# Filler matmuls on the tensor engine before its longer waits

A Trainium2 kernel in raw Bass, reviewed for correctness before it was run.

## The reference

~~~python
import math
import jax, jax.numpy as jnp
from jax import lax
import numpy as np
D_MODEL = 1024
BATCH = 1
SEQ = 256
DEPTH = 2
CHUNK = 64
D_MIX = D_MODEL
D_POOL = D_MIX // 2
POOL_WINDOWS = (2, 4, 8, 16)
N_POOL_GROUPS = len(POOL_WINDOWS)
POOL_GROUP = D_POOL // N_POOL_GROUPS
D_MLSTM = D_MIX - D_POOL
N_MLSTM_HEADS = 4
MLSTM_HEAD_DIM = D_MLSTM // N_MLSTM_HEADS
CONV_WIDTH = 4
D_IN = D_POOL + 4 * D_MLSTM + 2 * N_MLSTM_HEADS
D_FF_DENSE = ((8 * D_MODEL // 3 + 127) // 128) * 128
N_EXPERTS = 8
TOP_K = 2
D_FF_EXPERT = 7 * D_MODEL // 2
N_DENSE_LAYERS = (DEPTH + 1) // 2
N_MOE_LAYERS = DEPTH // 2
ALPHA = (2 * DEPTH) ** 0.25
BETA = (8 * DEPTH) ** -0.25
LN_EPS = 1e-5
kernel_name = "hybrid_pool_mlstm_moe_deepnorm"
def layer_norm(x, g, b):
    xf = x.astype(jnp.float32)
    mu = jnp.mean(xf, axis=-1, keepdims=True)
    xc = xf - mu
    var = jnp.mean(xc * xc, axis=-1, keepdims=True)
    return (xc * lax.rsqrt(var + LN_EPS) * g.astype(jnp.float32) + b.astype(jnp.float32)).astype(x.dtype)
def pool_mixer(u, w_maps, scale):
    bsz, s, _ = u.shape
    uf = u.astype(jnp.float32)
    P = jnp.concatenate([jnp.zeros_like(uf[:, :1]), jnp.cumsum(uf, axis=1)], axis=1)
    t = jnp.arange(s)
    outs = []
    for g, w in enumerate(POOL_WINDOWS):
        sl = slice(g * POOL_GROUP, (g + 1) * POOL_GROUP)
        Pg = P[:, :, sl]
        lead = jnp.pad(Pg[:, : s + 1 - w], ((0, 0), (w - 1, 0), (0, 0)))
        count = jnp.minimum(t + 1, w).astype(jnp.float32)[None, :, None]
        outs.append((Pg[:, 1:] - lead) / count - uf[:, :, sl])
    d = jnp.stack(outs, axis=2)
    y = jnp.einsum('bsgc,gcd->bsgd', d, w_maps.astype(jnp.float32)).reshape(bsz, s, D_POOL)
    return (y * scale.astype(jnp.float32)).astype(u.dtype)
def causal_conv_silu(u, w, b):
    K = w.shape[0]
    s = u.shape[1]
    up = jnp.pad(u, ((0, 0), (K - 1, 0), (0, 0)))
    y = up[:, 0:s] * w[0]
    for j in range(1, K):
        y = y + up[:, j:j + s] * w[j]
    return jax.nn.silu(y + b)
def mlstm_chunkwise(q, k, v, i_pre, f_pre):
    bsz, s, H, Dh = q.shape
    nc, L = s // CHUNK, CHUNK
    def chunks(a):
        return a.astype(jnp.float32).reshape(bsz, nc, L, H, Dh).transpose(0, 3, 1, 2, 4)
    def chunks_g(a):
        return a.astype(jnp.float32).reshape(bsz, nc, L, H).transpose(0, 3, 1, 2)
    qc = chunks(q)
    kc = chunks(k) * (Dh ** -0.5)
    vc = chunks(v)
    ig = chunks_g(i_pre)
    logf = jax.nn.log_sigmoid(chunks_g(f_pre))
    b = jnp.cumsum(logf, axis=-1)
    g = b[..., -1]
    a = g[..., None] - b + ig
    m_loc = jnp.max(a, axis=-1)
    wa = jnp.exp(a - m_loc[..., None])
    C_loc = jnp.einsum('bhclv,bhclk->bhcvk', wa[..., None] * vc, kc)
    n_loc = jnp.einsum('bhcl,bhclk->bhck', wa, kc)
    def step(carry, inp):
        C, n, m = carry
        g_c, m_l, C_l, n_l = inp
        m_new = jnp.maximum(g_c + m, m_l)
        s_old = jnp.exp(g_c + m - m_new)
        s_loc = jnp.exp(m_l - m_new)
        C_new = s_old[..., None, None] * C + s_loc[..., None, None] * C_l
        n_new = s_old[..., None] * n + s_loc[..., None] * n_l
        return (C_new, n_new, m_new), (C, n, m)
    init = (jnp.zeros((bsz, H, Dh, Dh), jnp.float32), jnp.zeros((bsz, H, Dh), jnp.float32),
            jnp.zeros((bsz, H), jnp.float32))
    xs = (jnp.moveaxis(g, 2, 0), jnp.moveaxis(m_loc, 2, 0), jnp.moveaxis(C_loc, 2, 0), jnp.moveaxis(n_loc, 2, 0))
    _, (C_prev, n_prev, m_prev) = lax.scan(step, init, xs)
    C_prev = jnp.moveaxis(C_prev, 0, 2)
    n_prev = jnp.moveaxis(n_prev, 0, 2)
    m_prev = jnp.moveaxis(m_prev, 0, 2)
    Dlog = b[..., :, None] - b[..., None, :] + ig[..., None, :]
    causal = jnp.tril(jnp.ones((L, L), dtype=bool))
    Dlog = jnp.where(causal, Dlog, -jnp.inf)
    inter = b + m_prev[..., None]
    m_t = jnp.maximum(jnp.max(Dlog, axis=-1), inter)
    W = jnp.exp(Dlog - m_t[..., None]) * jnp.einsum('bhctk,bhcsk->bhcts', qc, kc)
    s_inter = jnp.exp(inter - m_t)
    num = jnp.einsum('bhcts,bhcsv->bhctv', W, vc) + s_inter[..., None] * jnp.einsum('bhcvk,bhctk->bhctv', C_prev, qc)
    den = jnp.sum(W, axis=-1) + s_inter * jnp.einsum('bhck,bhctk->bhct', n_prev, qc)
    h = num / jnp.maximum(jnp.abs(den), jnp.exp(-m_t))[..., None]
    return h.transpose(0, 2, 3, 1, 4).reshape(bsz, s, H, Dh)
def hybrid_mixer(x, w_in, b_gates, conv_w, conv_b, pool_w, pool_scale, mlstm_g, w_out):
    bsz, s, _ = x.shape
    H, Dh = N_MLSTM_HEADS, MLSTM_HEAD_DIM
    z = x @ w_in
    o0 = D_POOL
    u_pool = z[..., :o0]
    qk = z[..., o0:o0 + 2 * D_MLSTM]
    v = z[..., o0 + 2 * D_MLSTM:o0 + 3 * D_MLSTM]
    o_pre = z[..., o0 + 3 * D_MLSTM:o0 + 4 * D_MLSTM]
    gates = z[..., o0 + 4 * D_MLSTM:] + b_gates
    y_pool = pool_mixer(u_pool, pool_w, pool_scale)
    qk = causal_conv_silu(qk, conv_w, conv_b)
    q = qk[..., :D_MLSTM].reshape(bsz, s, H, Dh)
    k = qk[..., D_MLSTM:].reshape(bsz, s, H, Dh)
    h = mlstm_chunkwise(q, k, v.reshape(bsz, s, H, Dh), gates[..., :H], gates[..., H:])
    mu = jnp.mean(h, axis=-1, keepdims=True)
    hc = h - mu
    h = hc * lax.rsqrt(jnp.mean(hc * hc, axis=-1, keepdims=True) + LN_EPS)
    h = h.reshape(bsz, s, D_MLSTM) * mlstm_g.astype(jnp.float32)
    y_m = (jax.nn.sigmoid(o_pre.astype(jnp.float32)) * h).astype(x.dtype)
    return jnp.concatenate([y_pool, y_m], axis=-1) @ w_out
def swiglu(x, wg, wu, wd):
    return (jax.nn.silu(x @ wg) * (x @ wu)) @ wd
def moe_swiglu(x, w_router, b_router, wg, wu, wd):
    logits = (x @ w_router).astype(jnp.float32) + b_router.astype(jnp.float32)
    top_v, top_i = lax.top_k(logits, TOP_K)
    top_w = jax.nn.softmax(top_v, axis=-1)
    combine = jnp.sum(jax.nn.one_hot(top_i, N_EXPERTS, dtype=jnp.float32) * top_w[..., None], axis=-2)
    combine = combine.astype(x.dtype)
    out = jnp.zeros_like(x)
    for e in range(N_EXPERTS):
        out = out + combine[..., e:e + 1] * swiglu(x, wg[e], wu[e], wd[e])
    return out
def setup_inputs(seed: int = 0) -> dict:
    key = jax.random.key(seed)
    ks = jax.random.split(key, 24)
    f32 = jnp.float32
    H = N_MLSTM_HEADS
    nrm = lambda k, shape, scale: jax.random.normal(k, shape, f32) * scale
    x = nrm(ks[0], (BATCH, SEQ, D_MODEL), 1.0)
    w_in = nrm(ks[1], (DEPTH, D_MODEL, D_IN), D_MODEL ** -0.5)
    gate_bias0 = jnp.concatenate([jnp.zeros((H,), f32), jnp.linspace(3.0, 6.0, H, dtype=f32)])
    b_gates = gate_bias0[None, :] + nrm(ks[2], (DEPTH, 2 * H), 0.1)
    conv_w = nrm(ks[3], (DEPTH, CONV_WIDTH, 2 * D_MLSTM), CONV_WIDTH ** -0.5)
    conv_b = nrm(ks[4], (DEPTH, 2 * D_MLSTM), 0.02)
    pool_w = nrm(ks[5], (DEPTH, N_POOL_GROUPS, POOL_GROUP, POOL_GROUP), POOL_GROUP ** -0.5)
    pool_scale = 1.0 + nrm(ks[6], (DEPTH, D_POOL), 0.1)
    mlstm_g = 1.0 + nrm(ks[7], (DEPTH, D_MLSTM), 0.1)
    w_out = nrm(ks[8], (DEPTH, D_MIX, D_MODEL), BETA * D_MIX ** -0.5)
    ln1_g = 1.0 + nrm(ks[9], (DEPTH, D_MODEL), 0.05)
    ln1_b = nrm(ks[10], (DEPTH, D_MODEL), 0.02)
    ln2_g = 1.0 + nrm(ks[11], (DEPTH, D_MODEL), 0.05)
    ln2_b = nrm(ks[12], (DEPTH, D_MODEL), 0.02)
    wg_dense = nrm(ks[13], (N_DENSE_LAYERS, D_MODEL, D_FF_DENSE), D_MODEL ** -0.5)
    wu_dense = nrm(ks[14], (N_DENSE_LAYERS, D_MODEL, D_FF_DENSE), D_MODEL ** -0.5)
    wd_dense = nrm(ks[15], (N_DENSE_LAYERS, D_FF_DENSE, D_MODEL), BETA * D_FF_DENSE ** -0.5)
    w_router = nrm(ks[16], (N_MOE_LAYERS, D_MODEL, N_EXPERTS), D_MODEL ** -0.5)
    b_router = nrm(ks[17], (N_MOE_LAYERS, N_EXPERTS), 0.01)
    wg_exp = nrm(ks[18], (N_MOE_LAYERS, N_EXPERTS, D_MODEL, D_FF_EXPERT), D_MODEL ** -0.5)
    wu_exp = nrm(ks[19], (N_MOE_LAYERS, N_EXPERTS, D_MODEL, D_FF_EXPERT), D_MODEL ** -0.5)
    wd_exp = nrm(ks[20], (N_MOE_LAYERS, N_EXPERTS, D_FF_EXPERT, D_MODEL), BETA * D_FF_EXPERT ** -0.5)
    return {"x": x, "w_in": w_in, "b_gates": b_gates, "conv_w": conv_w, "conv_b": conv_b,
            "pool_w": pool_w, "pool_scale": pool_scale, "mlstm_g": mlstm_g, "w_out": w_out,
            "ln1_g": ln1_g, "ln1_b": ln1_b, "ln2_g": ln2_g, "ln2_b": ln2_b,
            "wg_dense": wg_dense, "wu_dense": wu_dense, "wd_dense": wd_dense,
            "w_router": w_router, "b_router": b_router,
            "wg_exp": wg_exp, "wu_exp": wu_exp, "wd_exp": wd_exp}
def reference(x, w_in, b_gates, conv_w, conv_b, pool_w, pool_scale, mlstm_g, w_out,
              ln1_g, ln1_b, ln2_g, ln2_b, wg_dense, wu_dense, wd_dense,
              w_router, b_router, wg_exp, wu_exp, wd_exp):
    for l in range(DEPTH):
        mix = hybrid_mixer(x, w_in[l], b_gates[l], conv_w[l], conv_b[l], pool_w[l],
                           pool_scale[l], mlstm_g[l], w_out[l])
        h = layer_norm(ALPHA * x + mix, ln1_g[l], ln1_b[l])
        j = l // 2
        if l % 2 == 0:
            f = swiglu(h, wg_dense[j], wu_dense[j], wd_dense[j])
        else:
            f = moe_swiglu(h, w_router[j], b_router[j], wg_exp[j], wu_exp[j], wd_exp[j])
        x = layer_norm(ALPHA * h + f, ln2_g[l], ln2_b[l])
    return x
_drawn_inputs = setup_inputs
def setup_inputs(seed=0):
    import zlib
    import numpy as np
    out = dict(_drawn_inputs(seed))
    spreads = {}
    factors = {'conv_b': 8.0, 'b_router': 18.616}
    for name, (base, spread) in spreads.items():
        noise = np.random.default_rng([zlib.crc32(name.encode()), seed]).standard_normal(out[name].shape)
        drawn = base * np.exp(spread * noise) if base else spread * noise
        out[name] = __import__('jax').numpy.asarray(drawn.astype(out[name].dtype))
    for name, factor in factors.items():
        out[name] = (out[name] * factor).astype(out[name].dtype)
    return out
~~~

## The kernel before

This version passed the check below.

Parts that the change does not touch are left out, as marked.

~~~python
from contextlib import ExitStack
import numpy as np
import concourse.bass as bass
from concourse import mybir
F32 = mybir.dt.float32
F32R = mybir.dt.float32r
I32 = mybir.dt.int32
ALU = mybir.AluOpType
ACT = mybir.ActivationFunctionType
AX_X = mybir.AxisListType.X
P = 128
T = 256
TT = T // P
D = 1024
DK = D // P
HALF = 512
LAYERS = 2
HEADS = 4
DH = 128
GROUPS = 4
TAPS = 4
PAD = TAPS - 1
D_POOL = 512
D_MLSTM = 512
GATE_COL = D_POOL + 4 * D_MLSTM
F_DENSE = 2816
F_EXP = 3584
E = 8
TOP_K = 2
FBLK = 512
DENSE_BLOCKS = -(-F_DENSE // FBLK)
EBLK = 1024
EXP_WIDTH = [EBLK, EBLK, EBLK, 512]
EXP_BLOCKS = len(EXP_WIDTH)
assert sum(EXP_WIDTH) == F_EXP
ALPHA = (2 * LAYERS) ** 0.25
EPS = 1e-5
QK_SCALE = DH ** -0.5
WIDE, NARROW = 128, 64
ITEM_CAP = [WIDE, NARROW, WIDE, NARROW, WIDE, NARROW, WIDE, NARROW]
ITEM_RANK = [0, 4, 1, 5, 2, 6, 3, 7]
MAX_OVER = 4
MAX_ITEMS = E + MAX_OVER
PAIRS = E // 2 - 1
UNIT = 2048
RAW = 6
RING = RAW + 3
SPLIT = 3
AHEAD = SPLIT - 1
MIXER_KINDS = [(k, h) for k in "qkvpo" for h in range(2)] + [("w", h) for h in range(4)]
MIXER_UNITS = len(MIXER_KINDS)
DENSE_CHUNKS = F_DENSE // P
DENSE_LAST = DENSE_CHUNKS - 4 * (DENSE_BLOCKS - 1)
assert DENSE_LAST == 2
ITEM_UNITS = 3 * F_EXP * D // (P * UNIT)
# ... lines 56 to 63 left out
DENSE_ORDER = [(k, b, h) for k, b in block_order(DENSE_BLOCKS) for h in range(2 if b < DENSE_BLOCKS - 1 else 1)]
ITEM_ORDER = [(k, b, q) for k, b in block_order(EXP_BLOCKS) for q in range(EXP_WIDTH[b] * D // (P * UNIT))]
assert len(ITEM_ORDER) == ITEM_UNITS
DENSE_UNITS = len(DENSE_ORDER)
# ... lines 68 to 78 left out
GATE_END = {last_unit("g", b): b for b in range(EXP_BLOCKS)}
UP_END = {last_unit("u", b): b for b in range(EXP_BLOCKS)}
DOWN_START = {ITEM_ORDER.index(("d", b, 0)): b for b in range(EXP_BLOCKS)}
TURN = {10: 0, 20: 1, 32: 2, 38: 3}
SCATTER = {2: 0, 4: 1, 6: 2, 8: 3}
STEP_SLOTS, STEP_PICK = 16, 20
GATHER = {33: 0, 38: 1}
TAKE = {36: 0, 40: 1}
C_ID, C_TRI, C_ONES = 0, 128, 256
C_IOTA = C_ONES + T
C_LT = C_IOTA + P
C_INV = C_LT + E * E
C_CE = C_INV + GROUPS * 16
C_RANK = C_CE + E
C_CAP = C_RANK + E
C_BIG = C_CAP + E
C_SEL = C_BIG + E
C_END = C_SEL + HEADS * P
R_LN = {(1, "g"): 0, (1, "b"): 16, (2, "g"): 32, (2, "b"): 48}
R_CONVB, R_POOLS, R_MG, R_CONVW = 64, 80, 88, 96
# ... lines 99 to 109 left out
def build(nc, x, w_in, b_gates, conv_w, conv_b, pool_w, pool_scale, mlstm_g, w_out, ln1_g, ln1_b, ln2_g, ln2_b,
          wg_dense, wu_dense, wd_dense, w_router, b_router, wg_exp, wu_exp, wd_exp, consts, out):
    with ExitStack() as ctx:
        def sb(name, shape, dt=F32):
            return ctx.enter_context(nc.sbuf_tensor(name, shape, dt))
        def sem(name):
            return ctx.enter_context(nc.semaphore(name))
# ... lines 117 to 123 left out
        XG, EH = DK * P, (EBLK + 512) // P * P
        parts = sb("parts", [P, 2 * (XG + EH) + TT * P + P], F32R)
        ln_row = sb("ln_row", [P, 2, D])
        cst = sb("cst", [P, C_END])
# ... lines 128 to 138 left out
        ARENA = 9080
# ... lines 140 to 161 left out
        POOL_CONVS = (3, 6)
        DVE_CONVS = tuple(c for c in range(8) if c not in POOL_CONVS)
# ... lines 164 to 172 left out
        r_i, r_f, r_l, r_negm, r_m = (rows[0:HEADS, n, :] for n in range(5))
        y_hi, y_lo = (shaped(parts[:, n * 2048:(n + 1) * 2048], [8, T]) for n in range(2))
        cols = sb("cols", [P, 2, TT, HEADS])
        guard = sb("guard", [P, TT, HEADS])
# ... lines 177 to 182 left out
        dh = carve([2, T])
        dh_hi, dh_lo = (shaped(parts[:, n * 2048:(n + 1) * 2048], [2, 4, T]) for n in range(2))
        xt_hi, xt_lo = (x[:].rearrange("p k t -> p (k t)").rearrange("p (t d) -> p t d", t=TT) for x in (x_hi, x_lo))
        xg_hi, xg_lo = (shaped(parts[:, n * XG:(n + 1) * XG], [DK, P]) for n in range(2))
        fold = parts[:, XG:2 * XG]
        eh_hi, eh_lo = (shaped(parts[:, 2 * XG + n * EH:2 * XG + (n + 1) * EH], [EH // P, P]) for n in range(2))
        pick = shaped(parts[:, 2 * (XG + EH):2 * (XG + EH) + TT * P], [TT, P])
        shift = parts[:, 2 * (XG + EH) + TT * P:]
        esg = carve([EBLK], 2048)
        eh = carve([EBLK])
# ... lines 193 to 222 left out
        psum = ctx.enter_context(nc.psum_tensor("bank", [P, 8, HALF], F32))
        bank = [psum[:, n, :] for n in range(8)]
        ident = cst[:, C_ID:C_ID + P]
        tri = cst[:, C_TRI:C_TRI + P]
# ... lines 227 to 276 left out
        SUM_BANKS = [(0, 1), (4, 5)]
        TURN_BANKS = [(2, 3), (6, 7)]
        NORM = {1: (1, 0), 2: (2, 0), 3: (1, 1), 4: (2, 1)}
        Y_PARTS = [(slice(None), slice(0, 2)), (slice(None), slice(2, 4))] + \
                  [(slice(None), slice(GROUPS, 8), slice(t * P, (t + 1) * P)) for t in range(TT)]
        SCORE_BANKS = (5, 6, 7, 4)
        PV_BANKS = (7, 6)
        POOL_BANKS = (5, 2)
        GATHER_BANKS = ((3, 7), (2, 6))
        FIRST_BANKS = ((4, 6), (5, 7))
        TAIL_BANKS = (2, 3, 6, 7)
        GATE, UP = 2, 6
        def wide_bank(n, width, rows=P):
            return psum[0:rows, n:n + 2, :].rearrange("p a b -> p (a b)")[:, 0:width]
        def turned_fills(b):
            return min(2 * b + 2, 2 * EXP_BLOCKS - 1)
        FILLS = turned_fills(EXP_BLOCKS - 1)
# ... lines 294 to 327 left out
        CHUNKS_MIXER = 3 + 3 + 1 + 3 + 3 + 3
        CHUNKS_DENSE = 3 * (DENSE_BLOCKS - 1) + (DENSE_LAST - 1) + 3
# ... lines 330 to 354 left out
        def _(sp):
# ... lines 356 to 397 left out
            def item_loads(i, e, first=False):
                for u, (kind, b, half) in enumerate(ITEM_ORDER):
                    load(MOE_UNIT0 + u, expert_source(kind, b, half, e), i, first)
            item_loads(0, 0, first=True)
            sp.wait_ge(table_ready, 1)
            with sp.Fori(1, E) as i:
# ... lines 404 to 416 left out
            for n in range(2):
                c = slice(n * HALF, (n + 1) * HALF)
                sp.wait_ge(out_ready, n + 1)
                sp.dma_start(out_d[:, 1, c], tokens[:, 1, c]).then_inc(out_done, 16)
# ... lines 421 to 514 left out
        def _(act):
# ... lines 516 to 532 left out
            def turn(s):
                if s:
                    norm_std(s, 0)
                for t in range(TT):
# ... lines 537 to 539 left out
                    for k in range(DK // 2):
                        src = bank[TURN_BANKS[t][0]][:, k * P:(k + 1) * P]
                        if s == 0:
                            a.copy(xf[:, t, k, :], src).then_inc(xf_act, 1)
# ... lines 544 to 711 left out
            def narrow_item(i, p, wide_next):
                for u in range(ITEM_UNITS):
                    round_hi(MOE_UNIT0 + u + AHEAD, i)
                    if u in GATE_END or u in UP_END:
                        act.wait_ge(unit_done, i * ITEM_UNITS + (MOE_UNIT0 + u + 1))
                        b, n = (GATE_END[u], GATE) if u in GATE_END else (UP_END[u], UP)
                        w = EXP_WIDTH[b]
                        c0 = HALF if n == UP and w == HALF else 0
                        if n == UP and w > HALF:
                            act.wait_ge(fold_mm, 2 * EXP_BLOCKS * p + 2 * b + 1)
                        elif n == GATE and b:
                            act.wait_ge(fold_mm, 2 * EXP_BLOCKS * p + 2 * b)
                        a.copy(fold[NARROW:, c0:c0 + w], psum[NARROW:, n:n + 2, :].rearrange("p a b -> p (a b)")[:, 0:w]) \
                            .then_inc(foldin_ready, 1)
                    if u - 1 in GATE_END:
# ... lines 727 to 744 left out
            for n in range(2):
                act.wait_ge(gather_mm, n + 1)
                a.copy(four(xg_hi, n), bank[FIRST_BANKS[n][0]]).then_inc(xg_ready, 1)
            wide_item(0, False, first=True)
            with act.Fori(0, PAIRS) as p:
                narrow_item(p * 2 + 1, p, True)
                wide_item(p * 2 + 2, False)
            narrow_item(E - 1, PAIRS, True)
            act.wait_ge(table_ready, 1)
            n_over = act.value_load(order_int[0:1, MAX_ITEMS:MAX_ITEMS + 1], min_val=0, max_val=MAX_OVER)
            with act.If(0 < n_over):
                with act.Fori(0, MAX_OVER) as j:
                    with act.If(j < n_over):
                        wide_item(j + E, True)
            for t in range(TT):
                norm_std(4, t)
        @block.vector
        def _(dve):
# ... lines 763 to 772 left out
            def turn(s):
                for t in range(TT):
# ... lines 775 to 777 left out
                    for k in range(DK // 2, DK):
                        src = bank[TURN_BANKS[t][1]][:, (k - 4) * P:(k - 3) * P]
                        if s == 0:
                            v.tensor_copy(xf[:, t, k, :], src).then_inc(xf_dve, 1)
# ... lines 782 to 937 left out
            def residual_half(s, t, n):
                c = slice(n * HALF, (n + 1) * HALF)
                dve.wait_ge(*sum_event(s, t, n))
                st.then(v.scalar_tensor_tensor(out=work[:, t, c], in0=tokens[:, t, c], scalar=ALPHA,
# ... lines 942 to 1111 left out
            def build_pick(i, wide):
# ... lines 1113 to 1116 left out
                for picks in ((wide_picks, wide_slots) if wide else (narrow_picks, narrow_slots)):
                    if picks in (wide_picks, narrow_picks):
                        picks(lambda t: item_cur[:, t:t + 1])
                    else:
                        picks(lambda t: item_cur[:, t:t + 1], lambda t: item_cur[:, TT + t:TT + t + 1])
            def add_scattered(i, q, psum=bank[4]):
                t, n = divmod(q, 2)
                dve.wait_ge(scat_mm, 4 * i + q + 1)
                w = work[:, t, n * HALF:(n + 1) * HALF]
                v.tensor_tensor(w, w, psum[:, :], ALU.add).then_inc(acc_done, 1)
            def hidden(i, b, rows):
                dve.wait_ge(esilu, i * EXP_BLOCKS + (b + 1))
# ... lines 1129 to 1153 left out
                        dve.wait_ge(table_ready, 1)
                        build_pick(i + 1, wide_next)
            def narrow_item(i, p, wide_next):
                for u in range(ITEM_UNITS):
                    subtract_lo(MOE_UNIT0 + u + AHEAD, i)
                    if u - 1 in UP_END:
                        b = UP_END[u - 1]
                        dve.wait_ge(fold_mm, 2 * EXP_BLOCKS * p + (2 * b + 2))
                        dve.wait_ge(eturn_mm, i * FILLS + 2 * b)
                        hidden(i, b, NARROW)
                    if u in TURN:
                        b = TURN[u]
                        n, j = EXP_WIDTH[b] // P, 8 if b == EXP_BLOCKS - 1 else 0
                        dve.wait_ge(ehi_ready, i * FILLS + turned_fills(b))
                        v.tensor_tensor(eh_hi[:, j:j + n, NARROW:],
                                        bank[5][:, 0:n * NARROW].rearrange("p (j c) -> p j c", c=NARROW),
                                        eh_hi[:, j:j + n, 0:NARROW].bitcast(F32),
                                        ALU.subtract).then_inc(elo_ready, 2 if b < EXP_BLOCKS - 1 else 1)
                    if u - 1 in SCATTER:
                        add_scattered(i - 1, SCATTER[u - 1])
                    if u == STEP_PICK:
                        build_pick(i + 1, wide_next)
            start_sums()
            ahead()
            for n in range(2):
                if n:
                    ahead()
                dve.wait_ge(gather_mm, 2 + n + 1)
                v.tensor_copy(xg_lo[:, 4 * n:4 * n + 4, :].rearrange("p k c -> p (k c)"), bank[FIRST_BANKS[n][1]]) \
                    .then_inc(xgfirst_ready, 1)
            wide_item(0, False, first=True)
            with dve.Fori(0, PAIRS) as p:
                narrow_item(p * 2 + 1, p, True)
                wide_item(p * 2 + 2, False)
            narrow_item(E - 1, PAIRS, True)
            dve.wait_ge(table_ready, 1)
            n_over = dve.value_load(order_int[0:1, MAX_ITEMS:MAX_ITEMS + 1], min_val=0, max_val=MAX_OVER)
            with dve.If(0 < n_over):
                with dve.Fori(0, MAX_OVER) as j:
                    with dve.If(j < n_over):
                        wide_item(j + E, True)
            for t in range(TT):
                for n in range(2):
                    q = 2 * t + n
                    add_scattered(n_over + (E - 1), q, bank[TAIL_BANKS[q]])
                    dve.wait_ge(acc_done, 4 * (n_over + (E - 1)) + (q + 1))
                    st.add(v.bn_stats(stats[:, t, n, :], work[:, t, n * HALF:(n + 1) * HALF]))
                normalise(4, t)
            dve.wait_ge(ln_in, 32 * 4)
            dve.wait_ge(xhat_ready, TT * 4)
            for n in range(2):
                c = slice(n * HALF, (n + 1) * HALF)
                st.then(v.tensor_tensor(work[:, 1, c], work[:, 1, c], ln_row[:, 0, c], ALU.mult))
                v.tensor_tensor(tokens[:, 1, c], work[:, 1, c], ln_row[:, 1, c], ALU.add).then_inc(out_ready, 1)
        @block.tensor
        def _(pe):
            mm = nc.tensor.matmul
            tr = nc.tensor.transpose
            def arrived(n, i=0):
                pe.wait_ge(lo_ready, i * ITEM_UNITS + (n + 1))
            def product(psum, left, right, first, last):
                mm(psum, left[0], right[0], start=first, stop=False)
                mm(psum, left[0], right[1], start=False, stop=False)
                return mm(psum, left[1], right[0], start=False, stop=last)
            def logits(t, ks):
                for k in ks:
                    pe.wait_ge(*xf_event(3, t, k // 4))
                    last = mm(bank[0][:, t * E:(t + 1) * E], xf[:, t, k, :], rout_w[:, k, :],
                              start=k == 0, stop=k == DK - 1)
                return last
            def turn(s, tiles=range(TT)):
                for t in tiles:
                    if s == 0:
                        pe.wait_ge(x_in[t], 16)
                    else:
                        pe.wait_ge(xhat_ready, TT * (s - 1) + t + 1)
                    src = tokens if s == 0 else work
                    for k in range(DK):
                        last = tr(bank[TURN_BANKS[t][k // 4]][:, (k % 4) * P:(k % 4 + 1) * P],
                                  src[:, t, k * P:(k + 1) * P], ident)
                        if k % 4 == 3:
                            last.then_inc(turned, 1)
            def x_parts(k, c=slice(None)):
                return x_hi[:, k, c], x_lo[:, k, c]
            def first_product(psum, hi, lo, s):
                pe.wait_ge(xhi_ready, 2 * TT * s + TT)
                for k in range(4):
                    mm(psum, hi[:, k, :], x_hi[:, k, :], start=k == 0, stop=False)
                    mm(psum, lo[:, k, :], x_hi[:, k, :], start=False, stop=False)
                pe.wait_ge(xlo_ready, 2 * TT * s + TT)
                for k in range(4):
                    mm(psum, hi[:, k, :], x_lo[:, k, :], start=False, stop=False)
            def mixer(l):
                def chunks(kind, half, free=None):
                    arrived(mixer_unit(l, kind, half))
                    hi, lo = parts_of(mixer_unit(l, kind, half), FBLK)
                    for c in range(4):
                        if half == 0 and free is not None:
                            pe.wait_ge(*free(c))
                        if kind == "q" and half == 0 and c == 0:
                            first_product(bank[c][:, 0:T], hi[:, :, 0:P], lo[:, :, 0:P], 2 * l)
                            continue
                        for kk in range(4):
                            w = (slice(None), kk, slice(c * P, (c + 1) * P))
                            last = product(bank[c][:, 0:T], (hi[w], lo[w]), x_parts(4 * half + kk),
                                           half == 0 and kk == 0, half == 1 and kk == 3)
                        if c == 3:
                            last.then_inc(unit_done, 1)
                        elif half == 1:
                            last.then_inc(chunk_done, 1)
                def gates():
                    if l == 0:
                        pe.wait_ge(gatew_ready, 2)
                    for n in range(2):
                        pe.wait_ge(*xf_event(2 * l, TT - 1, n))
                    for t in range(TT):
                        for k in range(DK):
                            last = mm(bank[6][0:32 + HEADS, t * P:(t + 1) * P], gate_w[:, l, k, :], xf[:, t, k, :],
                                      start=k == 0, stop=k == DK - 1)
                    last.then_inc(gates_mm, 1)
                if l == 0:
                    gates()
                chunks("q", 0)
                if l:
                    gates()
                else:
                    pe.wait_ge(par_in, 16 * 8)
                    tr(bank[4][:, 0:96], par_rows, ident[0:96, 0:96]).then_inc(par_turned, 1)
                    tr(bank[5][:, 0:64], par_rows2, ident[0:64, 0:64]).then_inc(par_turned, 1)
                pe.wait_ge(xlo_ready, 2 * TT * (2 * l + 1))
                chunks("q", 1)
                chunks("k", 0, lambda c: (zqk_ready, 8 * l + c + 1))
                chunks("k", 1)
                if l == 0:
                    pe.wait_ge(par_ready, 2)
                for half in range(2):
                    n = mixer_unit(l, "v", half)
                    arrived(n)
                    w = parts_of(n, FBLK)
                    for t in range(TT):
                        for kk in range(4):
                            last = product(bank[4 + t][:, :], x_parts(4 * half + kk, slice(t * P, (t + 1) * P)),
                                           (w[0][:, kk, :], w[1][:, kk, :]), half == 0 and kk == 0,
                                           half == 1 and kk == 3)
                        if t == TT - 1:
                            last.then_inc(unit_done, 1)
                        elif half == 1:
                            last.then_inc(chunk_done, 1)
                pe.wait_ge(rows_ready, l + 1)
                for n, r in enumerate((r_i, r_m)):
                    for t in range(TT):
                        c = (n * TT + t) * HEADS
                        last = tr(bank[6][:, c:c + HEADS], r[:, t * P:(t + 1) * P], ident[0:HEADS, 0:HEADS])
                last.then_inc(cols_mm, 1)
                for h in range(HEADS):
                    if h == 2:
                        pe.wait_ge(v_ready, TT * l + 1)
                    last = mm(bank[(7, 4)[h // 2]][:, (h % 2) * T:(h % 2 + 1) * T],
                              cst[0:HEADS, C_SEL + h * P:C_SEL + (h + 1) * P], r_negm, start=True, stop=True)
                    if h % 2:
                        last.then_inc(bcast_mm, 1)
# ... lines 1315 to 1320 left out
                for h, n in enumerate(SCORE_BANKS):
                    mm(bank[n][:, 0:T], qkT[:, HEADS + h, 0:P], qkT[:, h, :], start=True, stop=True)
                    mm(bank[n][:, T:T + P], qkT[:, HEADS + h, P:T], qkT[:, h, P:T], start=True, stop=True) \
                        .then_inc(score_mm, 1)
                chunks("o", 0, lambda c: (u_ready, GROUPS * l + c + 1))
# ... lines 1326 to 1328 left out
                for t in range(TT):
                    for h in range(HEADS):
                        for w, s in wts[t][h]:
                            mm(bank[4][:, t * HEADS + h:t * HEADS + h + 1], w, ones[:, 0:1],
                               start=s == 0, stop=s == t)
                for t in range(TT):
                    for h in range(HEADS):
                        for w, s in wts[t][h]:
                            last = mm(bank[PV_BANKS[t]][:, h * DH:(h + 1) * DH], w, v_sb[:, s, h * DH:(h + 1) * DH],
                                      start=s == 0, stop=s == t)
                    last.then_inc(pv_mm, 1)
                pe.wait_ge(poolw_in, 16 * (l + 1))
                def pool_maps(n):
                    for g in range(2):
                        pe.wait_ge(pool_ready, GROUPS * l + 2 * n + g + 1)
                        last = mm(bank[POOL_BANKS[n]][:, g * T:(g + 1) * T], pool_ws[:, 2 * n + g, :],
                                  ubuf[:, 2 * n + g, 16:], start=True, stop=True)
                    last.then_inc(pooly_mm, 1)
                pool_maps(0)
# ... lines 1348 to 1350 left out
                def project(units, t):
                    for half in range(2):
                        for q in units:
                            w = parts_of(mixer_unit(l, "w", q), D)
                            for kk in range(2):
                                y = (slice(None), 2 * q + kk, slice(t * P, (t + 1) * P))
                                r = (slice(None), kk, slice(half * HALF, (half + 1) * HALF))
                                last = product(bank[SUM_BANKS[t][half]][:, :], (y_hi[y], y_lo[y]),
                                               (w[0][r], w[1][r]), q == 0 and kk == 0, q == 3 and kk == 1)
# ... lines 1360 to 1375 left out
                arrived(mixer_unit(l, "w", 1))
                project([1], 0)
                project([1], 1)
                arrived(mixer_unit(l, "w", 3))
                for t in range(TT):
                    pe.wait_ge(ylo_ready, 4 * l + 3 + t)
                    project([2, 3], t)
            def dense():
                def gate_up(b):
                    n = dense_chunks(b)
                    whole = b == DENSE_BLOCKS - 1
                    for kind in "gu":
                        cols_ = slice(0, T) if kind == "g" else slice(T, 2 * T)
                        for half in range(1 if whole else 2):
                            unit = dense_unit(kind, b, half)
                            arrived(unit)
                            hi, lo = parts_of(unit, n * P)
                            if unit == dense_unit("g", 0, 1):
                                pe.wait_ge(xlo_ready, 2 * TT * 2)
                            ks = range(DK) if whole else range(4 * half, 4 * half + 4)
                            for j in range(n):
                                c = 4 * b + j
                                if kind == "g" and half == 0 and c >= 4:
                                    pe.wait_ge(dh_ready, c - 3)
                                if unit == DENSE_UNIT0 and j == 0:
                                    first_product(bank[2][:, cols_], hi[:, :, 0:P], lo[:, :, 0:P], 1)
                                    continue
                                for kk, k in enumerate(ks):
                                    w = (slice(None), kk, slice(j * P, (j + 1) * P))
                                    last = product(bank[(2, 3, 6, 7)[c % 4]][:, cols_], (hi[w], lo[w]), x_parts(k),
                                                   k == 0, k == DK - 1)
                                if j == n - 1:
                                    last.then_inc(unit_done, 1)
                                elif kind == "u" and (whole or half == 1):
                                    last.then_inc(chunk_done, 1)
                def down(pieces):
                    b = pieces[-1][0]
                    pe.wait_ge(dlo_ready, 4 * b + dense_chunks(b))
                    arrived(dense_unit("d", *pieces[-1]))
                    for t in range(TT):
                        for n in range(2):
                            for b, half in pieces:
                                w = parts_of(dense_unit("d", b, half), D)
                                for jj in range(2):
                                    j = 2 * half + jj
                                    y = (slice(None), b % 2, j, slice(t * P, (t + 1) * P))
                                    r = (slice(None), jj, slice(n * HALF, (n + 1) * HALF))
                                    last = product(bank[SUM_BANKS[t][n]][:, :], (dh_hi[y], dh_lo[y]),
                                                   (w[0][r], w[1][r]), b == 0 and j == 0,
                                                   b == DENSE_BLOCKS - 1 and jj == 1)
                                if (t, n) == (TT - 1, 1):
                                    last.then_inc(unit_done, 1)
                                elif b == DENSE_BLOCKS - 1:
                                    last.then_inc(chunk_done, 1)
                for b in range(DENSE_BLOCKS):
                    gate_up(b)
                    if b:
                        down([(b - 1, 0)])
                        if b < DENSE_BLOCKS - 1:
                            down([(b - 1, 1)])
                down([(DENSE_BLOCKS - 2, 1), (DENSE_BLOCKS - 1, 0)])
            pe.wait_ge(ident_in, 16)
            turn(0)
            mixer(0)
            turn(1)
            dense()
            turn(2)
            mixer(1)
            pe.wait_ge(router_in, 32)
            turn(3, [0])
            logits(0, range(0, 4))
            turn(3, [1])
            logits(0, range(4, DK))
            logits(1, range(DK)).then_inc(logit_mm, 1)
            pe.wait_ge(chosen_ready, 1)
            mm(bank[0][:, 2 * E:3 * E], tri, chosen[:, 0, :], start=True, stop=True)
            mm(bank[0][:, 3 * E:4 * E], ones, chosen[:, 0, :], start=True, stop=False)
            mm(bank[0][:, 3 * E:4 * E], tri, chosen[:, 1, :], start=False, stop=True).then_inc(pos_mm, 1)
            def gather_half(parts_, n, psum, width, c0):
                for k in range(4 * n, 4 * n + 4):
                    at_c = (k % 4) * P + c0
                    for t in range(TT):
                        last = mm(psum[:, at_c:at_c + width], parts_[:, t, k * P:(k + 1) * P], pick[:, t, 0:width],
                                  start=t == 0, stop=t == TT - 1)
                return last
            def gather(i, n, wide):
                hi, lo = GATHER_BANKS[n]
                if n == 0:
                    pe.wait_ge(pick_ready, 2 * i + 2)
                if wide:
                    gather_half(xt_hi, n, bank[hi], P, 0)
                    gather_half(xt_lo, n, bank[lo], P, 0).then_inc(gather_mm, 1)
                else:
                    gather_half(xt_hi, n, bank[hi], NARROW, 0)
                    gather_half(xt_lo, n, bank[hi], NARROW, NARROW).then_inc(gather_mm, 1)
            def scatter(i, q, psum=bank[4]):
                t, n = divmod(q, 2)
                if q == 0:
                    pe.wait_ge(ysb_ready, i + 1)
                    pe.wait_ge(scat_ready, i + 1)
                elif psum is bank[4]:
                    pe.wait_ge(acc_done, 4 * i + q)
                mm(psum, scat[:, t * P:(t + 1) * P], y_sb[:, n * HALF:(n + 1) * HALF],
                   start=True, stop=True).then_inc(scat_mm, 1)
            def one_pass(psum, left, right, first, last):
                mm(psum, left, right[0], start=first, stop=False)
                return mm(psum, left, right[1], start=False, stop=last)
            def unit(i, u, first, times, tokens_of, hidden_of):
                kind, b, q = ITEM_ORDER[u]
                n = MOE_UNIT0 + u
                if u == 0:
                    pe.wait_ge(xg_ready, 2 * i + 2)
                    if first:
                        pe.wait_ge(xgfirst_ready, 2)
                elif kind == "g" and q == 0:
                    pe.wait_ge(esilu, i * EXP_BLOCKS + b)
                elif kind == "u" and q == 0 and b:
                    pe.wait_ge(eh_ready, i * EXP_BLOCKS + b)
                arrived(n, i)
                if kind == "d":
                    w = parts_of(n, D)
                    if q == 0:
                        pe.wait_ge(elo_ready, i * FILLS + turned_fills(b))
                        if b == 0 and not first:
                            pe.wait_ge(ysb_ready, i)
                        if b == 0 and first:
                            pe.wait_ge(count_ready, 1)
                    for hw in range(2):
                        for jj in range(2):
                            j = (8 if b == EXP_BLOCKS - 1 else 0) + 2 * q + jj
                            r = (slice(None), jj, slice(hw * HALF, (hw + 1) * HALF))
                            last = times(bank[hw], hidden_of(j), (w[0][r], w[1][r]), b == 0 and q == 0 and jj == 0,
                                         b == EXP_BLOCKS - 1 and q == 1 and jj == 1)
                else:
                    width = EXP_WIDTH[b]
                    w = parts_of(n, width)
                    kn = UNIT // width
                    for kk in range(kn):
                        k = kn * q + kk
                        for hf in range(width // HALF):
                            r = (slice(None), kk, slice(hf * HALF, (hf + 1) * HALF))
                            last = times(bank[(GATE if kind == "g" else UP) + hf], tokens_of(k), (w[0][r], w[1][r]),
                                         k == 0, k == DK - 1)
                last.then_inc(unit_done, 1)
            def slots(i):
                pe.wait_ge(pickc_ready, 2 * i + 2)
                for t in range(TT):
                    last = tr(bank[4][:, t * P:(t + 1) * P], pickc[:, t, :], ident)
                last.then_inc(st_mm, 1)
            def wide_item(i, wide_next, first=False):
                for u in range(ITEM_UNITS):
                    unit(i, u, first, product, lambda k: (xg_hi[:, k, :], xg_lo[:, k, :]),
                         lambda j: (eh_hi[:, j, :], eh_lo[:, j, :]))
                    if first and u == 1:
                        mm(bank[0][:, 4 * E:5 * E], ones, chosen[:, 0, :], start=True, stop=False)
                        mm(bank[0][:, 4 * E:5 * E], ones, chosen[:, 1, :], start=False, stop=True) \
                            .then_inc(count_mm, 1)
                    if u in TURN or u - 1 in TURN and TURN[u - 1] < EXP_BLOCKS - 1:
# ... lines 1534 to 1549 left out
            def narrow_item(i, p, wide_next):
                for u in range(ITEM_UNITS):
                    unit(i, u, False, one_pass, lambda k: xg_hi[:, k, :], lambda j: eh_hi[:, j, :])
                    if u - 1 in GATE_END or u - 1 in UP_END:
                        b, up = (GATE_END[u - 1], 0) if u - 1 in GATE_END else (UP_END[u - 1], 1)
                        w = EXP_WIDTH[b]
                        c0 = HALF if up and w == HALF else 0
                        pe.wait_ge(foldin_ready, 2 * EXP_BLOCKS * p + (2 * b + up + 1))
                        for hf in range(w // HALF):
                            last = mm(bank[(GATE, UP)[up] + hf], shift, fold[:, c0 + hf * HALF:c0 + (hf + 1) * HALF],
                                      start=False, stop=True, skip_group_check=True)
                        last.then_inc(fold_mm, 1)
                    if u in TURN:
# ... lines 1563 to 1583 left out
            for n in range(2):
                gather_half(xt_lo, n, bank[FIRST_BANKS[n][1]], P, 0).then_inc(gather_mm, 1)
            wide_item(0, False, first=True)
            with pe.Fori(0, PAIRS) as p:
                narrow_item(p * 2 + 1, p, True)
                wide_item(p * 2 + 2, False)
            narrow_item(E - 1, PAIRS, True)
            pe.wait_ge(table_ready, 1)
            n_over = pe.value_load(order_int[0:1, MAX_ITEMS:MAX_ITEMS + 1], min_val=0, max_val=MAX_OVER)
            with pe.If(0 < n_over):
                with pe.Fori(0, MAX_OVER) as j:
                    with pe.If(j < n_over):
                        wide_item(j + E, True)
            last_item = n_over + (E - 1)
            pe.wait_ge(xg_ready, 2 * last_item + 4)
# ... lines 1599 to 1616 left out
_INS = ["x", "w_in", "b_gates", "conv_w", "conv_b", "pool_w", "pool_scale", "mlstm_g", "w_out", "ln1_g", "ln1_b",
        "ln2_g", "ln2_b", "wg_dense", "wu_dense", "wd_dense", "w_router", "b_router", "wg_exp", "wu_exp", "wd_exp"]
def kernel(**inputs):
# ... lines 1620 to 1623 left out
    for name in _INS:
        a = np.ascontiguousarray(inputs[name])
        arrays[f"in_{name}"] = a
        args.append(nc.dram_tensor(f"in_{name}", a.shape, mybir.dt.from_np(a.dtype), kind="ExternalInput").ap())
    c = constant_table()
    arrays["consts"] = c
    args.append(nc.dram_tensor("consts", c.shape, F32, kind="ExternalInput").ap())
    out = nc.dram_tensor("out", (1, T, D), F32, kind="ExternalOutput").ap()
# ... lines 1632 to 1635 left out
~~~

## The change

The tensor engine idles while other engines finish the layer norms, the rounding of the turned activations and the routing, and its clock gate slows it after such idle stretches. The change adds a helper, `keep_busy`, that issues full-width float32r matmuls on data already in `parts` and writes results nobody reads into PSUM banks that are free at that point. The helper runs before the norm waits of turns 1 and 2, before the first product of the dense layer and of the second mixer, and around the router steps. The real matmuls that follow should then start at the full clock.

~~~diff
--- before.py
+++ after.py
@@ -1220,13 +1220,18 @@
                     pe.wait_ge(*xf_event(3, t, k // 4))
                     last = mm(bank[0][:, t * E:(t + 1) * E], xf[:, t, k, :], rout_w[:, k, :],
                               start=k == 0, stop=k == DK - 1)
                 return last
+            def keep_busy(n, psum):
+                for _ in range(n):
+                    mm(psum, parts[:, 0:P], parts[:, HALF:2 * HALF], start=True, stop=True)
             def turn(s, tiles=range(TT)):
                 for t in tiles:
                     if s == 0:
                         pe.wait_ge(x_in[t], 16)
                     else:
+                        if s < 3:
+                            keep_busy(10 if t == 0 else 2, bank[TURN_BANKS[t][0]])
                         pe.wait_ge(xhat_ready, TT * (s - 1) + t + 1)
                     src = tokens if s == 0 else work
                     for k in range(DK):
                         last = tr(bank[TURN_BANKS[t][k // 4]][:, (k % 4) * P:(k % 4 + 1) * P],
@@ -1235,8 +1240,10 @@
                             last.then_inc(turned, 1)
             def x_parts(k, c=slice(None)):
                 return x_hi[:, k, c], x_lo[:, k, c]
             def first_product(psum, hi, lo, s):
+                if s:
+                    keep_busy(7, bank[0])
                 pe.wait_ge(xhi_ready, 2 * TT * s + TT)
                 for k in range(4):
                     mm(psum, hi[:, k, :], x_hi[:, k, :], start=k == 0, stop=False)
                     mm(psum, lo[:, k, :], x_hi[:, k, :], start=False, stop=False)
@@ -1442,16 +1449,19 @@
             turn(2)
             mixer(1)
             pe.wait_ge(router_in, 32)
             turn(3, [0])
+            keep_busy(5, bank[1])
             logits(0, range(0, 4))
             turn(3, [1])
             logits(0, range(4, DK))
             logits(1, range(DK)).then_inc(logit_mm, 1)
+            keep_busy(10, bank[4])
             pe.wait_ge(chosen_ready, 1)
             mm(bank[0][:, 2 * E:3 * E], tri, chosen[:, 0, :], start=True, stop=True)
             mm(bank[0][:, 3 * E:4 * E], ones, chosen[:, 0, :], start=True, stop=False)
             mm(bank[0][:, 3 * E:4 * E], tri, chosen[:, 1, :], start=False, stop=True).then_inc(pos_mm, 1)
+            keep_busy(6, bank[1])
             def gather_half(parts_, n, psum, width, c0):
                 for k in range(4 * n, 4 * n + 4):
                     at_c = (k % 4) * P + c0
                     for t in range(TT):
~~~

## The check

The check is the build for the chip, then a run in the instruction-level simulator with its race detector on. The run must end, and the outputs must be finite and agree with the reference within bounds. The ways it can end:

A. it passes
B. a data race: two accesses to the same memory (SBUF, PSUM or DRAM) that nothing orders, a PSUM bank conflict among them
C. a semaphore race: a wait that different increments can meet, or an increment or clear that is not ordered with a wait and can change what the wait sees
D. deadlock or hang: instructions wait on each other for ever, whether the build finds the cycle, the simulator stops, or the run times out
E. NaN or inf turns up in an output or on the way
F. wrong values: finite, but they differ from the reference by more than the check allows
G. a read of memory that was never written or still holds another tile's data, or an access out of bounds
H. the build refuses the kernel: no space, an operand or instruction that the hardware rules do not allow, or a check of the builder such as low-precision accumulation
I. the chip stops the program with an error

## The review, before the run

The new instructions are `mm(psum, parts[:, 0:P], parts[:, HALF:2 * HALF], start=True, stop=True)`. They add no wait and no increment, so every semaphore count stays as it was. What can break is the read of `parts[:, 0:1024]`, the bank each call overwrites, and open accumulation groups.

**Reads of `parts`, RAW and initialisation**
- In turn(1), dense's `first_product` and the router calls, columns 0:128 and 512:1024 are `y_hi` groups 0, 2 and 3. `project` has already read all eight groups, and it waited up to `ylo_ready` 4l+4.
- In turn(2) and mixer(1)'s `first_product` they are `dh_hi[:, 0, 0]` and `dh_hi[:, 0, 2:4]`. DENSE_BLOCKS is 6, so parity 0 last held block 4, which has four full chunks. The last `down` waited for `dlo_ready` 4*5+2 = 22, which is every chunk.
- No call runs at s = 0, when `parts` is still unwritten: `turn` takes the `else` branch only for s > 0, and `first_product` tests `if s`.

**Reads of `parts`, WAR**
- The next writers of these columns are `dh_hi` after dense gate/up, the pool part of `y_hi` after `pooly_mm`, and `xg_hi` after `act.wait_ge(gather_mm, n + 1)`.
- Each follows an increment on a later matmul. The Trainium skill's TensorE page says matmuls start and complete in program order, so the fillers have finished by then.
- `pick`, built during routing, starts at column 5120. `shift` follows it, `fold` is 1024:2048, and `eh_hi` starts at 2048. None overlaps the read.

**PSUM banks**
- turn(1), banks 2 and 6: bank 2 last held pool map 1 and bank 6 the turned heads of tile 1. Both feed y, and `ylo_ready` closed that chain before `project([2, 3], t)`.
- turn(2), banks 2 and 6: dense chunks 20 and 18 were the last there. Their readers produce dh, and `dlo_ready` 22 covers them.
- Dense and mixer(1) `first_product`, bank 0: it held the t=0, n=0 sum. `residual_half` reads it before the norm that raises `xhat_ready`, and the preceding turn waited for that on both tiles. The turned data being evacuated is in banks 2, 3, 6 and 7, so bank 0 does not collide. In mixer(1) the real product then restarts bank 0 with `start=k == 0`.
- After `turn(3, [0])`, bank 1: this is the t=0, n=1 sum, consumed before `xhat_ready` 5. The t=1 sums, possibly still being read, are in banks 4 and 5.
- After the logits, bank 4: this is the t=1, n=0 sum, consumed before `xhat_ready` 6, which `turn(3, [1])` waited for. The vector engine reads logits in bank 0 meanwhile.
- After `pos_mm`, bank 1: nobody reads it until the first expert's down product, which starts with `start=True`.

**Accumulation groups**
- Each filler opens and closes its own group. The sum groups in banks 0, 1 and 4 have already ended with stop.
- The logits group for t=0 is open across `turn(3, [1])`, but it lies in bank 0 and no filler goes there in that window.

**Shapes, rules and numerics**
- A 128x128 stationary operand, a 128x512 moving operand and a one-bank fp32 output match existing `product` calls.
- `parts` is declared F32R, so its producers round. The filler results are finite and never read.
- Roughly 60 extra matmuls cannot time out the run.

**Least trusted place**
The bank 2 filler at the head of `turn(1)` deserves the least trust. It now precedes the `xhat_ready` wait, and the end of the mixer that turns the heads is partly left out. A reader of bank 2 or 6 outside the y chain would race there. The shown bank tables and the y waits leave no such reader.

Chances: A 0.88, B 0.06, C 0.01, D 0.01, E 0.005, F 0.015, G 0.01, H 0.01, I 0.00.

Forecast: A

## The result

The version passed the check. It also gave the right result on a Trainium2 chip.

## An earlier try

An earlier version of this change failed with a data race:

~~~text
PsumBankConflict: PSUM bank conflict (core 0): PE WRITE(bank) and the earlier DVE READ(bank) both use PSUM bank 4, partitions 0-31, and nothing orders them: the earlier instruction is DVE instruction #382 and engine PE is only synchronized with DVE instructions through #381. Two engines may not access one 2048-byte PSUM bank within the same 32-partition quadrant at the same time, reads included and whether or not their bytes overlap (here partitions 0-127 on DVE and 0-127 on PE): the bank is one single-ported RAM per partition and the hardware does not arbitrate. On trn2 the NEFF runs to completion and NRT reports TRAINIUM_NC_ERROR_TYPE_PSUM_COLLISION (NRT_EXEC_COMPLETED_WITH_ERR, code 1004), a colliding read can return corrupted data and a colliding Activation or DVE write is mostly dropped; measured for every pairing of a PE write, an Activation read or write and a DVE read or write in one block, clean across quadrants and across banks. Order the two with a semaphore wait, or put them on different banks. (neuron-cc's scheduler fences such pairs, in a pass concourse does not run; Tile serializes the accesses to each PSUM bank.)
[cut]
~~~

From that version to this one:

~~~diff
--- before.py
+++ after.py
@@ -1444,19 +1444,19 @@
             pe.wait_ge(ident_in, 16)
             turn(0)
             mixer(0)
             turn(1)
             dense()
             turn(2)
             mixer(1)
             pe.wait_ge(router_in, 32)
             turn(3, [0])
-            keep_busy(5, bank[4])
+            keep_busy(5, bank[1])
             logits(0, range(0, 4))
             turn(3, [1])
             logits(0, range(4, DK))
             logits(1, range(DK)).then_inc(logit_mm, 1)
             keep_busy(10, bank[4])
             pe.wait_ge(chosen_ready, 1)
             mm(bank[0][:, 2 * E:3 * E], tri, chosen[:, 0, :], start=True, stop=True)
             mm(bank[0][:, 3 * E:4 * E], ones, chosen[:, 0, :], start=True, stop=False)
             mm(bank[0][:, 3 * E:4 * E], tri, chosen[:, 1, :], start=False, stop=True).then_inc(pos_mm, 1)
~~~

## Which parts matter

Each of these was run through the same check:

- the change without its part at lines 1229 to 1229 (from `pe.wait_ge(xhat_ready, TT * (s - 1) + t + 1)`) of the kernel before: passed the check
- the change without its part at lines 1239 to 1239 (from `pe.wait_ge(xhi_ready, 2 * TT * s + TT)`) of the kernel before: passed the check

## Why

The change adds only `mm(psum, parts[:, 0:P], parts[:, HALF:2 * HALF], start=True, stop=True)`. It touches no semaphore, so what matters is the bank each call overwrites and the columns of `parts` it reads. The accepted version passed with the race detector on.

**The router filler after `turn(3, [0])`.** The earlier try decides this place. With `keep_busy(5, bank[4])` the check stopped on a bank conflict: a PE write against an earlier DVE read of bank 4, with PE synchronised only through DVE #381 and the read at #382.

`turn(3, [0])` waits for `xhat_ready` at TT * 2 + 0 + 1 = 5, which is tile 0's norm. By `SUM_BANKS = [(0, 1), (4, 5)]`, bank 4 holds tile 1's first sum, and count 5 says nothing about that. The matching reader is tile 1's `residual_half`. That DVE #382 is this instruction is an inference from the bank number.

The accepted line is `keep_busy(5, bank[1])`. Bank 1 holds tile 0's second sum, which must be read before tile 0 can be normalised, so count 5 covers it. Between the two versions only this bank number differs.

**The filler after the logits.** `keep_busy(10, bank[4])` names the bank that failed earlier, but it stands after `turn(3, [1])`, whose wait is for 6. That count covers tile 1. The same bank is wrong before that wait and right after it.

**Turns 1 and 2.** Here the filler stands before the turn's own `xhat_ready` wait, so something earlier must free banks 2 and 6. In the mixer, `pe.wait_ge(ylo_ready, 4 * l + 3 + t)` before the last projections follows from the readers of those banks, as far as the printed bank tables show. In the dense layer, `pe.wait_ge(dlo_ready, 4 * b + dense_chunks(b))` does this at 4 * 5 + 2 = 22, all chunks. Filling a bank of `SUM_BANKS` at that point would write over a sum that the residual may not have read. Not run.

**`first_product`.** Bank 0 held tile 0's first sum, and the preceding turn has passed both tiles' waits. The turned values being evacuated lie in `TURN_BANKS`, which are 2, 3, 6 and 7. The `if s` guard keeps the filler away from s = 0, when nothing printed has yet written these columns of `parts`. Without the guard the simulator would then be expected to meet NaN or an unwritten read. Not run.

**Open groups.** The logits group of tile 0 stays open in bank 0 across `turn(3, [1])`, and no filler goes to bank 0 in that window. The Trainium skill's PSUM page says that a first matmul clears the written bits of the whole bank on its quadrants and overwrites the elements it addresses, so a filler there would break the sum. Not run.

**Reads of `parts`.** Columns 0:128 and 512:1024 belong to `y_hi`, then `dh_hi`, then `y_hi` again, then `xg_hi`. The next overwrite after routing waits, as in `act.wait_ge(gather_mm, n + 1)`, for a matmul issued after the fillers, and matmuls complete in program order.

**What the runs leave open.** Leaving out the turn filler, or the `first_product` filler, also passed, so neither is needed for correctness. These runs do not isolate the other fillers, and no run above shows whether the tensor engine's clock stayed up or the kernel got faster.

## On a chip

This version gave the right result on a Trainium2 chip, so little is left open for correctness. Whether the fillers keep the clock up there is not shown; the Trainium skill's TensorE page says the clock gate follows a free-running activity window, so it takes a measurement on the chip to tell.

## The review in hindsight

The forecast was right, and the deciding step was matching each filler's bank to the wait before it. For the call after `turn(3, [0])` the review wrote that bank 1 is consumed before `xhat_ready` 5 and that "The t=1 sums, possibly still being read, are in banks 4 and 5." That is the hazard on which the earlier try stopped. It also noted that bank 4 is consumed before `xhat_ready` 6, for which `turn(3, [1])` waits, which is why the later filler may use it.

The ranking can be argued with, though it did not prove false. The review put the least trust in the bank 2 filler of `turn(1)` because the end of the mixer is partly left out, and no race turned up there. The router filler is the place where a small slip is known to race: it sits between tile 0's wait and tile 1's, so half of the sum banks are free and half may not be, and the earlier try failed there with a bank of tile 1. The review had the numbers 5 and 6 in hand and could have named that place as well.

## What to carry to other kernels

When filler work is given a scratch PSUM bank, find the bank's last reader and check that a wait already passed at that point covers it; the same bank can be wrong before one tile's wait and right after the next. A result nobody reads can still conflict: the tool message above forbids two engines on one bank and quadrant at the same time, "reads included and whether or not their bytes overlap". Check too that no accumulation group is open in that bank, since a starting matmul clears its written bits.
